# A change to a kernel

A Trainium2 kernel in Tile. Each change is traced through the code before it is run; then its result is given, and at the end why.

## The inputs

From the reference program:

~~~python
D_MODEL = 1024
BATCH = 1
SEQ = 256
DEPTH = 2
HEAD_DIM = 64
GDN_WIDTH = 3 * D_MODEL // 8
CONV_WIDTH = D_MODEL // 4
FOX_WIDTH = D_MODEL - GDN_WIDTH - CONV_WIDTH
MIX_WIDTH = GDN_WIDTH + CONV_WIDTH + FOX_WIDTH
GDN_HEADS = GDN_WIDTH // HEAD_DIM
FOX_HEADS = FOX_WIDTH // HEAD_DIM
GDN_SHORT_CONV = 4
GDN_CHUNK = 64
CONV_KERNEL = 31
FOX_BLOCK = 128
FFN_DENSE = ((8 * D_MODEL // 3 + 127) // 128) * 128
N_EXPERTS = 8
TOP_K = 2
FFN_EXPERT = 7 * D_MODEL // 2
MOE_BLOCK = 128
N_DENSE = (DEPTH + 1) // 2
N_MOE = DEPTH // 2
DEEPNORM_ALPHA = (2 * DEPTH) ** 0.25
DEEPNORM_BETA = (8 * DEPTH) ** -0.25
LN_EPS = 1e-5
NORM_EPS = 1e-6
IN_SIZES = (GDN_WIDTH, GDN_WIDTH, GDN_WIDTH, GDN_HEADS, GDN_HEADS, GDN_WIDTH,
            2 * CONV_WIDTH,
            FOX_WIDTH, FOX_WIDTH, FOX_WIDTH, FOX_HEADS)
IN_COLS = sum(IN_SIZES)
DEPTH_2 = 1
CHUNK = 64
Q_BLOCK = 128
A_HEADS = 8
A_HEAD_DIM = 64
A_WIDTH = A_HEADS * A_HEAD_DIM
IDX_HEADS = 4
IDX_DIM = 64
TOPK_MAX = 256
def setup_inputs(seed=0):
    out = dict(first_inputs(seed))
    for name, value in second_inputs(seed + 1).items():
        if name != "x":
            out[name + "_2"] = value
    return out
def setup_inputs(seed=0):
    import zlib
    import numpy as np
    out = dict(_drawn_inputs(seed))
    spreads = {}
    factors = {'gdn_norm_w': 3.026,
     'cnv_dw_b': 3.656,
     'cnv_ln_g': 3.473,
     'cnv_ln_b': 7.7,
     'ffn1_norm_2': 4.639,
     'mix_norm_2': 3.427,
     'a_q_gain_2': 8.0,
     'a_k_gain_2': 8.0,
     'ssm_lambda_re_2': 64.0,
     'ssm_lambda_im_2': 27.8,
     'ssm_log_dt_2': 30.232,
     'ssm_b_re_2': 39.816,
     'ssm_b_im_2': 40.448,
     'ssm_c_re_2': 40.36,
     'ssm_c_im_2': 39.4,
     'mem_norm_2': 8.0,
     'm_q_gain_2': 8.0,
     'm_k_gain_2': 8.0,
     'ffn2_norm_2': 7.118,
     'final_norm_2': 7.762,
     'rel_bias_2': 4.414}
    for name, (base, spread) in spreads.items():
        noise = np.random.default_rng([zlib.crc32(name.encode()), seed]).standard_normal(out[name].shape)
        drawn = base * np.exp(spread * noise) if base else spread * noise
        out[name] = jnp.asarray(drawn.astype(out[name].dtype))
    for name, factor in factors.items():
        out[name] = (out[name] * factor).astype(out[name].dtype)
    return out
~~~

## The kernel

This version passes the check below. Parts that the changes do not touch are left out, as marked.

~~~python
import math
from contextlib import ExitStack, contextmanager
import numpy as np
import concourse.bass as bass
import concourse.tile as tile
from concourse import mybir
F32 = mybir.dt.float32
F32R = mybir.dt.float32r
BF16 = mybir.dt.bfloat16
I32 = mybir.dt.int32
U32 = mybir.dt.uint32
AF = mybir.ActivationFunctionType
ALU = mybir.AluOpType
AX = mybir.AxisListType
LOGEXP, SILU, TANH = "natural_log_exp_and_others", "silu_and_others", "exp_and_others"
P = 128
D = 1024
KC = D // P
T = 256
NEG = -1.0e30
ALPHA = math.sqrt(2.0)
F1 = 2816
FE = 3584
NE = 8
# ... lines 25 to 31 left out
    same = (r // 64) == (c // 64)
# ... lines 33 to 82 left out
class Net:
    def __init__(self, ctx, tc, A, dbg=None):
# ... lines 85 to 87 left out
        E = ctx.enter_context
        self.cp = E(tc.tile_pool(name="consts", bufs=1))
        self.raw = E(tc.tile_pool(name="raw", bufs=4))
        self.wp = E(tc.tile_pool(name="wp", bufs=3))
        self.ap = E(tc.tile_pool(name="act", bufs=1))
        self.dp = E(tc.tile_pool(name="dram", bufs=1, space=bass.MemoryType.DRAM))
# ... lines 94 to 106 left out
        self.bias_t, self.places = {}, [(self.raw, "raw")] * 4
# ... lines 108 to 119 left out
    def bias(self, v):
# ... lines 121 to 125 left out
    def col1(self, n):
        o, w = OFF1[n]
        return self.p1[:, o:o + w]
# ... lines 129 to 134 left out
    def load(self, src, n=2048):
        pool, tag = self.places.pop(0)
        self.places.append((pool, tag))
        raw = pool.tile([P, 2048], F32, name="raw", tag=tag, bufs=4 if tag == "raw" else 1)
        self.nc.sync.dma_start(raw[:, :n], src)
        return raw
    def part(self, raw, o=0, m=1024):
        nc = self.nc
        wh = self.wp.tile([P, 1024], F32R, name="wh")
        nc.scalar.activation(wh[:, :m], raw[:, o:o + m], AF.Copy)
        wl = self.wp.tile([P, 1024], F32R, name="wl")
        nc.vector.tensor_tensor(wl[:, :m], raw[:, o:o + m], wh[:, :m].bitcast(F32), op=ALU.subtract)
        return wh[:, :m], wl[:, :m]
    def weights(self, src, n=2048):
        raw = self.load(src, n)
# ... lines 150 to 156 left out
    def banks(self, **tags):
        with self.tc.tile_pool(name="ps", bufs=1, space=bass.MemoryType.PSUM, reuse_waits="tile") as pool:
            self.pp, self.tags = pool, tags
            yield
    def ps(self, tag, name):
        return self.pp.tile([P, 512], F32, name=f"{tag}_{name}", tag=tag, bufs=self.tags[tag])
# ... lines 163 to 174 left out
    def proj_a(self, src, xT, tiles=2, parts=None):
        xh, xl = xT
        parts = parts or self.weights(src, 1024 * tiles)
        ps = self.ps("a", "pA").rearrange("p (t n) -> p t n", t=2)
        for t, (wh, wl) in enumerate(parts):
            wh = wh.rearrange("p (k c) -> p k c", k=8)
            wl = wl.rearrange("p (k c) -> p k c", k=8)
            for k in range(8):
                self.mm3(ps[:, t, :], wh[:, k, :], wl[:, k, :], xh[:, k, :], xl[:, k, :], k == 0, k == 7)
        return ps
    def proj_b(self, src, xT, cols=256, nk=8, parts=None):
        xh, xl = xT
        ps = self.ps("a", "pB").rearrange("p (t n) -> p t n", t=2)
        k0 = 0
        for wh, wl in parts or self.weights(src, nk * cols):
            wh = wh.rearrange("p (k c) -> p k c", c=cols)
            wl = wl.rearrange("p (k c) -> p k c", c=cols)
            n = wh.shape[1]
            for t in range(2):
                for k in range(n):
                    s = slice(t * P, t * P + P)
                    self.mm3(ps[:, t, :cols], xh[:, k0 + k, s], xl[:, k0 + k, s], wh[:, k, :], wl[:, k, :],
                             k0 + k == 0 and t == 0, k0 + k == nk - 1)
            k0 += n
        return ps
# ... lines 200 to 203 left out
        ps = self.ps("a", "pS")
# ... lines 205 to 207 left out
        ps = self.ps(tag, "pSt").rearrange("p (t n) -> p t n", t=2)
# ... lines 209 to 238 left out
        src = self.A[name]
# ... lines 240 to 244 left out
        nc.scalar.activation(out, in_, AF.Ln, bias=self.bias(eps), scale=scale)
        return nc.scalar.activation(out, out, AF.Exp, scale=-0.5)
    def sigmoid(self, t, src):
        S = self.nc.scalar
        S.activation(t, src, AF.Exp, scale=-1.0)
        S.activation(t, t, AF.Ln, bias=self.bias(1.0))
        return S.activation(t, t, AF.Exp, scale=-1.0)
    def table(self, name, after=None):
# ... lines 253 to 257 left out
    def ffn(self, fp, s1, s3, s2, xT, evac, spare=iter(())):
        nc = self.nc
        nj = F1 // 256
        acc = [self.ps("acc", f"acc{i}") for i in range(4)]
# ... lines 262 to 279 left out
        prev = None
        for j in range(nj):
# ... lines 282 to 286 left out
            prev = cur
# ... lines 288 to 294 left out
    def mixer1(self, l, x, xT):
        nc, A, ident = self.nc, self.A, self.ident
        V, S, PE = nc.vector, nc.scalar, nc.tensor
# ... lines 298 to 307 left out
        ps = self.proj_s("g", wS[l], xT, 18, mp.tile([18, T], F32, name="projs", tag="rowf"))
# ... lines 309 to 312 left out
        S.activation(ay, ay, AF.Exp, scale=-1.0)
        V.tensor_scalar(u1, ay, 1.0, None, op0=ALU.add)
        S.activation(lg, u1, AF.Ln)
        V.tensor_scalar(u1, u1, -1.0, None, op0=ALU.add)
        V.tensor_scalar(eq, u1, 0.0, None, op0=ALU.is_equal)
        V.tensor_tensor(u1, u1, eq, op=ALU.add)
        V.tensor_tensor(lg, lg, eq, op=ALU.add)
        V.reciprocal(u1, u1)
        V.tensor_tensor(lg, lg, ay, op=ALU.mult)
        V.tensor_tensor(lg, lg, u1, op=ALU.mult)
        V.scalar_tensor_tensor(y, y, 0.0, lg, op0=ALU.max, op1=ALU.add)
# ... lines 324 to 326 left out
        ps = self.ps("g", "cum").rearrange("p (t n) -> p t n", t=2)
# ... lines 328 to 338 left out
        rows = mp.tile([18, 2, T], F32R, name="rowsT")
        ps = self.ps("g", "rows")
# ... lines 341 to 350 left out
        V.tensor_tensor(kdc, gl, gc, op=ALU.subtract)
# ... lines 352 to 369 left out
        E = {}
# ... lines 371 to 471 left out
        def token_k(p):
# ... lines 473 to 476 left out
            pv = ps[:, :T].rearrange("p (t h d) -> p t h d", t=2, h=2)
# ... lines 478 to 554 left out
                pr = mp.tile([P, 6, T], F32, name="fp")
# ... lines 556 to 599 left out
        def scan():
# ... lines 601 to 604 left out
            st = None
            for j in range(4):
# ... lines 607 to 609 left out
                if j:
                    pv = self.ps("g", "ws")
# ... lines 612 to 616 left out
                if j < 3:
# ... lines 618 to 625 left out
                    st = sts[j % 2]
# ... lines 627 to 638 left out
        def conv():
# ... lines 640 to 648 left out
            dw, db = self.col1(f"dww{l}"), self.col1(f"dwb{l}")
            pc = self.ps("a", "conv").rearrange("p (c n) -> p c n", c=2)
            for c in range(2):
                for j in range(near, 31):
                    dg = mp.tile([P, P], F32, name="dgt", bufs=2)
                    S.activation(dg, ident, AF.Copy, scale=dw[:, c * 31 + j:c * 31 + j + 1])
# ... lines 655 to 675 left out
            lg_, lb_ = self.col1(f"clg{l}"), self.col1(f"clb{l}")
# ... lines 677 to 683 left out
        def gates():
            gsg = late[3]
            ps = self.proj_b(wB[l, 2], xT)
            S.activation(gate[:, :, 128:384], ps, AF.Copy)
# ... lines 688 to 691 left out
        V.tensor_copy(msc, self.col1(f"mix{l}"))
        V.tensor_scalar(msc[:, 0:3], msc[:, 0:3], self.col1(f"gnw{l}"), None, op0=ALU.mult)
        self.emit(inverse(), scan(), fox(), conv(), gates())
        mT = self.new_xT()
        for c in range(2):
            g = msc[:, 3 + c:4 + c]
            S.activation(mT[0][:, 3 + c, :], cv[:, c, :], AF.Copy, scale=g)
            V.scalar_tensor_tensor(mT[1][:, 3 + c, :], cv[:, c, :], g, mT[0][:, 3 + c, :].bitcast(F32),
                                   op0=ALU.mult, op1=ALU.subtract)
        self.split_t("f", mixed, mT, range(5, 8), gains=msc, src0=3)
        for t in range(2):
# ... lines 703 to 705 left out
            V.tensor_reduce(rs, sq.rearrange("p (h d) -> p h d", h=6), axis=AX.X, op=ALU.add)
            self.rsqrt(rs, rs, 1.0 / 64, 1e-6)
            V.tensor_tensor(sq.rearrange("p (h d) -> p h d", h=6), gate[:, t, :].rearrange("p (h d) -> p h d", h=6),
                            rs[:, :, None].to_broadcast([P, 6, 64]), op=ALU.mult)
# ... lines 710 to 712 left out
        self.split_t("g", mixed, mT, range(0, 3), gains=msc, src0=0)
        r, st = x, self.new_stats()
        for c in range(4):
            ps = self.proj_b(A["w_out"][l, c], mT)
            s = slice(c * 256, c * 256 + 256)
            V.scalar_tensor_tensor(r[:, :, s], x[:, :, s], ALPHA, ps, op0=ALU.mult, op1=ALU.add)
            for t in range(2):
                V.bn_stats(out=st[:, t, c, :], in_=r[:, t, s])
        return r, st
    def new_stats(self):
        return self.ap.tile([P, 2, 4, 6], F32, name="bnst")
    def moments(self, r, st, n):
        nc = self.nc
        mv, rs = self.ap.tile([P, 2, 2], F32, name="bnmv"), self.ap.tile([P, 2], F32, name="bnrs")
        for t in range(2):
            nc.vector.bn_aggr(out=mv[:, t, :], in_=st[:, t, :n, :])
        self.normed = self.rsqrt(rs, mv[:, :, 1], 1.0, 1e-5)
        return mv, rs
    def layer_norm_T(self, tp, tag, r, st, rows, name, n=4, z_="lnz", bufs=4):
        V, S = self.nc.vector, self.nc.scalar
        g, b = self.col1(name + "g"), self.col1(name + "b")
        mv, rs = self.moments(r, st, n)
        hi, lo = xT = self.new_xT()
        for h in range(2):
            s = slice(h * 512, h * 512 + 512)
            for t in range(2):
                V.tensor_scalar(r[:, t, s], r[:, t, s], mv[:, t, 0:1], rs[:, t:t + 1], op0=ALU.subtract, op1=ALU.mult)
        for k in range(0, 8, 2):
            ps = self.ps(tag, "tr").rearrange("p (k t n) -> p k t n", k=2, t=2)
            for i in range(2):
                for t in range(2):
                    self.nc.tensor.transpose(ps[:, i, t, :], r[:, t, (k + i) * P:(k + i) * P + P], self.ident)
            z = tp.tile([P, 2, T], F32, name="lnz", tag=z_, bufs=bufs)
            S.activation(z[:, 0, :], ps[:, 0].rearrange("p t n -> p (t n)"), AF.Identity, scale=g[:, k:k + 1], bias=b[:, k:k + 1])
            V.tensor_scalar(z[:, 1, :], ps[:, 1].rearrange("p t n -> p (t n)"), g[:, k + 1:k + 2], b[:, k + 1:k + 2],
# ... lines 748 to 757 stand in the diff
        mv, rs = self.ap.tile([P, 2, 2], F32, name="bnmv"), self.ap.tile([P, 2], F32, name="bnrs")
        self.table(LOGEXP, nc.scalar.activation(rs, st[:, :, 0, 0], AF.Copy))
        for t in range(2):
            nc.vector.bn_aggr(out=mv[:, t, :], in_=st[:, t, :2, :])
        self.rsqrt(rs, mv[:, :, 1], 1.0, 1e-5)
        for t in range(2):
            nc.vector.scalar_tensor_tensor(r[:, t, :], r[:, t, :], mv[:, t, 0:1], rows[:, 0, :], op0=ALU.subtract, op1=ALU.mult)
            nc.vector.scalar_tensor_tensor(r[:, t, :], r[:, t, :], rs[:, t:t + 1], rows[:, 1, :], op0=ALU.mult, op1=ALU.add)
        return r
    def to_T(self, tag, x):
        xT = self.new_xT()
        self.split_t(tag, x, xT, range(8))
        return xT
    def residual_ffn1(self, fp, l, x, xT, spare):
        A, nc = self.A, self.nc
        r, st = x, self.new_stats()
        def evac(t, h, ps):
            s = slice(h * 512, h * 512 + 512)
            nc.vector.scalar_tensor_tensor(r[:, t, s], x[:, t, s], ALPHA, ps, op0=ALU.mult, op1=ALU.add)
# ... lines 777 to 783 stand in the diff
        ps = self.proj_s("t", A["router"], xT, NE, fp.tile([NE, T], F32, name="projs", tag="oh", bufs=2))
        lg = fp.tile([P, 2, NE], F32, name="lg")
        V.tensor_copy(lg, ps)
        sel, gt = fp.tile([P, 2, NE], F32, name="sel"), fp.tile([P, 2, NE], F32, name="gt")
        iota = self.C["iota"]
        m8, f8, o2 = fp.tile([P, 2, 8], F32, name="m8"), fp.tile([P, 2, 2], F32, name="f8"), fp.tile([P, 2, 2, NE], F32, name="oh8")
        i8 = fp.tile([P, 2, 8], U32, name="i8")
# ... lines 791 to 794 left out
        V.tensor_tensor(o2, iota[:, None, None, :NE].to_broadcast([P, 2, 2, NE]), f8[:, :, :, None].to_broadcast([P, 2, 2, NE]), op=ALU.is_equal)
        V.tensor_tensor(sel, o2[:, :, 0], o2[:, :, 1], op=ALU.add)
        ps = self.ps("t", "pos").rearrange("p (t n) -> p t n", t=2)
        for t in range(2):
            if t:
                PE.matmul(ps[:, t, :NE], self.ones, sel[:, 0, :], start=True, stop=False, skip_group_check=True)
            PE.matmul(ps[:, t, :NE], self.C["strict"], sel[:, t, :], start=not t, stop=True, skip_group_check=True)
# ... lines 802 to 807 stand in the diff
            V.tensor_tensor(xl[:, t, :], x[:, t, :], xh[:, t, :].bitcast(F32), op=ALU.subtract)
        poss, gts = fp.tile([P, 2, NE], F32, name="poss"), fp.tile([P, 2, NE], F32, name="gts")
        cnt, rank, perm = fp.tile([P, NE], F32, name="cnt"), fp.tile([P, NE], F32, name="rank"), fp.tile([P, NE, NE], F32, name="perm")
        ids, idi, w2 = fp.tile([P, NE], F32, name="ids"), fp.tile([P, NE], I32, name="idi"), fp.tile([P, 2, NE, NE], F32, name="permw")
        def to_slots(dst, src):
            V.tensor_tensor(w2, src[:, :, None, :].to_broadcast([P, 2, NE, NE]), perm[:, None].to_broadcast([P, 2, NE, NE]), op=ALU.mult)
            V.tensor_reduce(dst, w2, axis=AX.X, op=ALU.add)
        def slots():
            pc = self.ps("t", "cnt")
            for t in range(2):
                PE.matmul(pc[:, :NE], self.ones, sel[:, t, :], start=t == 0, stop=t == 1)
            V.tensor_copy(cnt, pc[:, :NE])
            key = fp.tile([P, NE], F32, name="key")
            V.scalar_tensor_tensor(key, cnt, 8.0, iota[:, :NE], op0=ALU.mult, op1=ALU.subtract)
            V.memset(key[:, 0:1], 1.0e6)
            V.tensor_tensor(perm, key[:, None, :].to_broadcast([P, NE, NE]), key[:, :, None].to_broadcast([P, NE, NE]), op=ALU.is_gt)
            V.tensor_reduce(rank, perm, axis=AX.X, op=ALU.add)
            V.tensor_tensor(perm, iota[:, :NE, None].to_broadcast([P, NE, NE]), rank[:, None, :].to_broadcast([P, NE, NE]), op=ALU.is_equal)
            V.tensor_tensor(w2[:, 0], perm, iota[:, None, :NE].to_broadcast([P, NE, NE]), op=ALU.mult)
            V.tensor_reduce(ids, w2[:, 0], axis=AX.X, op=ALU.add)
            V.tensor_copy(idi, ids)
            to_slots(poss, pos)
        eid = {}
        def expert(s):
            if not s:
                return None
            if s not in eid:
                eid[s] = nc.values_load(idi[0:1, s:s + 1], engines=[mybir.EngineType.SP], min_val=0, max_val=NE - 1,
                                        skip_runtime_bounds_check_because="a sum of 0..7 over a row of a permutation matrix")
            return eid[s]
        def of(name, s, *at):
            a, e = A[name], expert(s)
            if e is None:
# ... lines 841 to 843 left out
        def gather(u, g):
            src = pos if u == (0,) else poss
            o = oh[u] = fp.tile([P, 2, P], F32R, name="oh", bufs=2)
            w = P // len(u)
            for t in range(2):
                for i, s in enumerate(u):
                    V.tensor_scalar(o[:, t, i * w:i * w + w], iota[:, :w], src[:, t, s:s + 1], None, op0=ALU.is_equal)
            if len(u) == 1:
                g += [fp.tile([P, 8, P], F32R, name=f"xe{c}", tag=f"xe{c}{u[0] % 2}") for c in "hl"]
# ... lines 853 to 869 stand in the diff
        def up(u, b, xe):
            pp = []
            for nm in ("moe_w1", "moe_w3"):
                ps = self.ps("a", "up")
                k0 = 0
                for c in range(2):
# ... lines 876 to 882 left out
                    raw = [self.load(of(nm, s, b, c)) for s in u]
                    for k in range(4):
                        for r, w in zip(half, raw):
                            PE.matmul(ps[r], xe[0][:, k0, r], w[:, k * 512:k * 512 + 512], start=k0 == 0, stop=k0 == 7, skip_group_check=True)
                        k0 += 1
                pp.append(ps)
            s = fp.tile([P, 512], F32, name="mos", bufs=2)
            self.last = S.activation(s, pp[0], AF.Silu)
            V.tensor_tensor(s, s, pp[1], op=ALU.mult)
            return s
        def down(u, b, s, py):
            pt = self.ps("t", "hT")
            for i in range(4):
                PE.transpose(pt[:, i * P:i * P + P], s[:, i * P:i * P + P], ident)
            ptv = pt.rearrange("p (k n) -> p k n", k=4)
            if len(u) == 1:
                hh, hl = fp.tile([P, 4, P], F32R, name="moh", bufs=2), fp.tile([P, 4, P], F32R, name="mol", bufs=2)
                S.activation(hh, ptv, AF.Copy)
                V.tensor_tensor(hl, ptv, hh.bitcast(F32), op=ALU.subtract)
            else:
                hf = fp.tile([P, 4, P], F32, name="mof", tag="moh", bufs=2)
                S.activation(hf, ptv, AF.Copy)
            k = 0
            for c in range(2):
                if len(u) == 1:
                    for wh, wl in self.weights(of("moe_w2", u[0], 2 * b + c)):
                        for h in range(2):
                            hs = slice(h * 512, h * 512 + 512)
                            self.mm3(py[h], hh[:, k, :], hl[:, k, :], wh[:, hs], wl[:, hs], b == 0 and k == 0, b == 6 and k == 3)
                        k += 1
                    continue
                raw = [self.load(of("moe_w2", s, 2 * b + c)) for s in u]
                for j in range(2):
                    for h in range(2):
                        for r, w in zip(half, raw):
# ... lines 918 to 924 stand in the diff
                S.activation(yh[:, hs], py[h], AF.Copy, scale=gp)
                V.scalar_tensor_tensor(yl[:, hs], py[h], gp, yh[:, hs].bitcast(F32), op0=ALU.mult, op1=ALU.subtract)
            for t in range(2):
                for h in range(2):
                    hs = slice(h * 512, h * 512 + 512)
                    pc = self.ps("t", "comb")
# ... lines 931 to 936 stand in the diff
            pt = self.ps("t", "ohT")
            for t in range(2):
                PE.transpose(pt[:, t * P:t * P + P], ohf[:, t, :], ident)
            S.activation(ohT, pt[:, :T].rearrange("p (t n) -> p t n", t=2), AF.Copy)
            pt = self.ps("t", "gp")
            for r, s in zip(half if len(u) == 2 else (slice(0, P),), u):
                for t in range(2):
                    PE.matmul(pt[r, 0:1], ohf[:, t, r], src[:, t, s:s + 1], start=t == 0, stop=t == 1, skip_group_check=True)
            V.tensor_copy(gp, pt[:, 0:1])
            return ohT, gp
# ... lines 947 to 950 left out
        xe, back = {u: [] for u in full + pairs}, {}
# ... lines 952 to 957 left out
        V.tensor_tensor(g[:, 0], m8[:, :, 1], m8[:, :, 0], op=ALU.subtract)
        self.table(SILU, S.activation(g[:, 1], g[:, 0], AF.Exp))
        V.tensor_scalar(g[:, 2], g[:, 1], 1.0, None, op0=ALU.add)
        V.reciprocal(g[:, 2], g[:, 2])
        V.tensor_tensor(g[:, 3], g[:, 1], g[:, 2], op=ALU.mult)
        for t in range(2):
            V.tensor_scalar(gt[:, t, :], o2[:, t, 0], g[:, 2, t:t + 1], None, op0=ALU.mult)
            V.scalar_tensor_tensor(gt[:, t, :], o2[:, t, 1], g[:, 3, t:t + 1], gt[:, t, :], op0=ALU.mult, op1=ALU.add)
        to_slots(gts, gt)
# ... lines 967 to 973 stand in the diff
            if prev[1] == 6:
                combine(py.pop(prev[0]), *back[prev[0]])
# ... lines 976 to 981 stand in the diff
            next(steps, None)
            if prev is not None:
                behind()
            next(steps, None)
            if b == 0:
# ... lines 987 to 1011 stand in the diff
            with self.tc.For_i(0, NE, 1) as e:
                one = fp.tile([P, 2, NE], F32, name="one")
                V.tensor_scalar(one[:, 0, :], iota[:, :NE], ecur, None, op0=ALU.is_equal)
                V.tensor_scalar(ecur, ecur, 1.0, None, op0=ALU.add)
                pe, ge = fp.tile([P, 2], F32, name="pe"), fp.tile([P, 2], F32, name="ge")
                for dst, src in ((pe, pos), (ge, gt)):
                    for t in range(2):
                        V.tensor_tensor(one[:, 1, :], one[:, 0, :], src[:, t, :], op=ALU.mult)
                        V.tensor_reduce(dst[:, t:t + 1], one[:, 1, :], axis=AX.X, op=ALU.add)
                o2, oT2 = fp.tile([P, 2, P], F32, name="o2", tag="xel0"), fp.tile([P, 2, P], F32, name="oT2", tag="xel1")
                pt, pg = self.ps("t", "o2"), self.ps("t", "g2")
                for t in range(2):
                    V.tensor_scalar(o2[:, t, :], iota, pe[:, t:t + 1], None, op0=ALU.is_equal)
                    PE.transpose(pt[:, t * P:t * P + P], o2[:, t, :], ident)
                    PE.matmul(pg[:, 0:1], o2[:, t, :], ge[:, t:t + 1], start=t == 0, stop=t == 1)
                V.tensor_copy(oT2, pt[:, :T].rearrange("p (t n) -> p t n", t=2))
                g2 = fp.tile([P, 1], F32, name="g2")
                V.tensor_copy(g2, pg[:, 0:1])
                x2 = fp.tile([P, 8, P], F32, name="x2", tag="xeh0")
                for k in range(8):
                    pg = self.ps("t", "g2")
# ... lines 1033 to 1039 stand in the diff
                    for nm in ("moe_w1", "moe_w3"):
                        ps = self.ps("a", "up2")
                        for c in range(2):
                            w = self.raw.tile([P, 2048], F32, name="raw")
                            nc.sync.dma_start(w, A[nm][bass.ds(e, 1), b, c].rearrange("o p n -> (o p) n"))
                            for k in range(4):
                                PE.matmul(ps, x2[:, 4 * c + k, :], w[:, k * 512:k * 512 + 512], start=c + k == 0, stop=c + k == 4)
                        pp.append(ps)
                    s2 = fp.tile([P, 512], F32, name="mos", bufs=2)
# ... lines 1049 to 1051 left out
                    for i in range(4):
                        PE.transpose(pt[:, i * P:i * P + P], s2[:, i * P:i * P + P], ident)
                    h2 = fp.tile([P, 4, P], F32, name="h2", tag="moh", bufs=2)
                    V.tensor_copy(h2, pt.rearrange("p (k n) -> p k n", k=4))
                    for c in range(2):
                        w = self.raw.tile([P, 2048], F32, name="raw")
                        nc.sync.dma_start(w, A["moe_w2"][bass.ds(e, 1), 2 * b + c].rearrange("o p n -> (o p) n"))
                        for h in range(2):
                            py = self.ps("a", "y2")
                            hs = slice(h * 512, h * 512 + 512)
                            for k in range(2):
                                PE.matmul(py, h2[:, 2 * c + k, :], w[:, k * 1024 + h * 512:k * 1024 + h * 512 + 512], start=k == 0, stop=k == 1)
                            if b + c == 0:
                                V.tensor_scalar(y2[:, hs], py, g2, None, op0=ALU.mult)
                            else:
                                V.scalar_tensor_tensor(y2[:, hs], py, g2, y2[:, hs], op0=ALU.mult, op1=ALU.add)
                for t in range(2):
                    for h in range(2):
                        hs = slice(h * 512, h * 512 + 512)
# ... lines 1071 to 1077 stand in the diff
        ss = tp.tile([P, 2], F32, name="rmss", bufs=2)
        xn = tp.tile([P, 2, D], F32, name="rmsx", **kw)
        for t in range(2):
            nc.scalar.activation(xn[:, t, :], x[:, t, :], AF.Square, accum_out=ss[:, t:t + 1])
        last = self.rsqrt(ss, ss, 1.0 / D, 1e-6)
        if silu:
            self.table(SILU, last)
        for t in range(2):
            nc.vector.tensor_scalar(xn[:, t, :], x[:, t, :], ss[:, t:t + 1], None, op0=ALU.mult)
        xT = self.new_xT()
        self.split_t(ps, xn, xT, range(8), gains=gains)
        return xT
    def ffn2(self, fp, i, x, xT=None):
        A, nc = self.A, self.nc
        xT = xT or self.rms_T("a", fp, x, self.col2(f"f{i}n"), silu=True)
# ... lines 1093 to 1099 left out
    def norm_heads(self, tp, ps, n, gain, out, tag="g", sq="nhsq"):
        nc = self.nc
        w = n * T
        pv = ps.rearrange("p c t -> p (c t)")
        sq = tp.tile([P, 512], F32, name=sq, bufs=2)
        nc.scalar.activation(sq[:, :w], pv, AF.Square)
        p2 = self.ps(tag, "nh")
        nc.tensor.matmul(p2[:, :w], self.C["one64"], sq[:, :w], start=True, stop=True)
        last = self.rsqrt(sq[:, :w], p2[:, :w], 1.0 / 64, 1e-6)
        nc.vector.scalar_tensor_tensor(out, pv, gain, sq[:, :w], op0=ALU.mult, op1=ALU.mult)
        return last
    def discretize(self):
        nc, A = self.nc, self.A
        V, S = nc.vector, nc.scalar
# ... lines 1114 to 1121 left out
        with self.tc.issue_after(self.normed.ins):
            S.activation(dt, c2("ldt"), AF.Exp)
        V.tensor_tensor(t1, lr, dt, op=ALU.mult)
        S.activation(self.mag, t1, AF.Exp)
        V.tensor_tensor(th, li, dt, op=ALU.mult)
# ... lines 1127 to 1137 left out
        with self.tc.issue_after(S.activation(sn, r, AF.Sin).ins):
            self.table(SILU, S.activation(cs, t1, AF.Sin))
        am, ai, den, fr, fi = (sm(f"s5_{i}") for i in range(8, 13))
        V.tensor_tensor(am, self.mag, cs, op=ALU.mult)
        V.tensor_scalar(am, am, -1.0, None, op0=ALU.add)
        V.tensor_tensor(ai, self.mag, sn, op=ALU.mult)
        V.tensor_tensor(t1, lr, lr, op=ALU.mult)
        V.tensor_tensor(t2, li, li, op=ALU.mult)
        V.tensor_tensor(den, t1, t2, op=ALU.add)
        V.reciprocal(den, den)
        V.tensor_tensor(t1, am, lr, op=ALU.mult)
        V.tensor_tensor(t2, ai, li, op=ALU.mult)
        V.tensor_tensor(fr, t1, t2, op=ALU.add)
        V.tensor_tensor(fr, fr, den, op=ALU.mult)
        V.tensor_tensor(t1, ai, lr, op=ALU.mult)
        V.tensor_tensor(t2, am, li, op=ALU.mult)
        V.tensor_tensor(fi, t1, t2, op=ALU.subtract)
        V.tensor_tensor(fi, fi, den, op=ALU.mult)
        self.s5 = cs, sn, fr, fi
    def keep(self, tp):
        t = tp.tile([P, 1024], F32, name="kept")
# ... lines 1159 to 1161 left out
    def keep_mem(self, tp, **kw):
        t = tp.tile([P, 1024], F32, name="keptm", **kw)
        self.mkT, self.mv = t[:, :512].rearrange("p (c t) -> p c t", c=2), t[:, 512:].rearrange("p (t n) -> p t n", t=2)
        return t
    def memory_load(self, fp, tags):
        mT = [fp.tile([P, 8, T], F32R, name="memT", tag=t) for t in tags]
        for i in range(2):
# ... lines 1169 to 1180 stand in the diff
        nc, A, ident = self.nc, self.A, self.ident
        V, S, PE = nc.vector, nc.scalar, nc.tensor
        kept = self.keep(tp)
        c2 = self.col2
        mem, xn = tp.tile([P, 2, D], F32, name="mem"), tp.tile([P, D], F32, name="memsq")
        nc.gpsimd.dma_start(mem, A["mem"])
        ss = tp.tile([P, 2], F32, name="memss")
        for t in range(2):
            S.activation(xn, mem[:, t, :], AF.Square, accum_out=ss[:, t:t + 1])
# ... lines 1190 to 1192 left out
        for t in range(2):
            V.tensor_scalar(mem[:, t, :], mem[:, t, :], ss[:, t:t + 1], None, op0=ALU.mult)
        yield
        mT = tuple(tp.tile([P, 8, T], F32R, name=f"memT{i}") for i in range(2))
        for k in range(0, 8, 2):
            self.split_t("a", mem, mT, range(k, k + 2), gains=c2("men"), src0=k)
            yield
        self.memd = [self.dp.tile([P, 8, T], F32R, name=f"memd{i}") for i in range(2)]
        for i in range(2):
            nc.gpsimd.dma_start(self.memd[i], mT[i])
# ... lines 1203 to 1206 left out
        ps = self.ps("a", "bv")
        PE.matmul(ps[:8, :], rb, bk, start=True, stop=True)
# ... lines 1209 to 1211 left out
        nc.gpsimd.dma_start(bass.AP(tensor=self.biasd.tensor, offset=self.biasd.offset, ap=[[400, 8], [8 * 400 + 1, 16], [1, 384]]),
                            bv[:, None, :384].to_broadcast([8, 16, 384]))
        yield
        bre, bim = (c2(n).rearrange("p (s c) -> p s c", c=16) for n in ("bre", "bim"))
        frb, fib = (f[:, :, None].to_broadcast([P, 8, 16]) for f in (fr, fi))
# ... lines 1217 to 1220 left out
        for i, (p, q, op) in enumerate(((bre, bim, ALU.subtract), (bim, bre, ALU.add))):
# ... lines 1222 to 1226 left out
        for i in range(2):
            for hf in range(2):
                ps = self.ps("a", "bbT")
                PE.transpose(ps[:, :P], bb[:, i, 4 * hf:4 * hf + 4].rearrange("p s g c -> p (s g c)"), ident)
# ... lines 1231 to 1245 left out
        while n < T:
# ... lines 1247 to 1251 left out
            V.tensor_tensor(cn, e1[:, :, 0:1], e2[:, :, 0:1], op=ALU.subtract)
            V.scalar_tensor_tensor(sn_, ch, 2.0, sh, op0=ALU.mult, op1=ALU.mult)
            m = n - 1
            cb, sb = cn.to_broadcast([P, 8, m]), sn_.to_broadcast([P, 8, m])
            for dst, p, q, op in ((ct, cb, sb, ALU.subtract), (stb, sb, cb, ALU.add)):
# ... lines 1257 to 1263 left out
        self.kept = self.dp.tile([P, 1024], F32, name="kept")
        nc.gpsimd.dma_start(self.kept, kept)
    def mixer2(self, x):
        nc, A, ident = self.nc, self.A, self.ident
        V, S, PE = nc.vector, nc.scalar, nc.tensor
        mp, c2 = self.mp, self.col2
        nc.gpsimd.dma_start(self.keep(mp), self.kept)
        nc.gpsimd.dma_start(self.keep_mem(mp), self.memk)
        xT = self.rms_T("g", mp, x, c2("mxn"))
        wA = A["w2_in_a"]
        half = (slice(0, 64), slice(64, 128))
        def mm(out, lhsT, rhs, start=True, stop=True, **kw):
            PE.matmul(out, lhsT, rhs, start=bool(start), stop=bool(stop), skip_group_check=True, **kw)
# ... lines 1277 to 1282 left out
        ps = self.proj_a(wA[2], xT)
        S.activation(us, ps, AF.Copy)
        ps = self.proj_a(wA[0], xT)
        S.activation(ki, ps[:, 0, :], AF.Copy)
        self.norm_heads(mp, ps[:, 1:2, :], 1, c2("akg"), ka)
        ps = self.proj_a(wA[1], xT)
        S.activation(qi, ps, AF.Copy)
        ps = self.proj_s("g", A["w2_in_s"], xT, 68, mp.tile([68, T], F32, name="projs"))
# ... lines 1291 to 1321 left out
        def states():
            for hf in range(2):
                py = self.ps("f", "ssy")
# ... lines 1325 to 1387 left out
        def memory(t):
# ... lines 1389 to 1395 left out
            pv = [q.rearrange("p (h n) -> p h n", h=2) for q in pp]
# ... lines 1397 to 1413 left out
        def attend(t):
# ... lines 1415 to 1444 left out
            pv = po.rearrange("p (c n) -> p c n", c=4)
# ... lines 1446 to 1454 left out
        def branch(lhs, src, evac):
            parts = self.weights(src)
            for t in range(2):
                for h in range(2):
                    ts, hs = slice(t * P, t * P + P), slice(h * 512, h * 512 + 512)
                    acc = self.ps("f", "br")
# ... lines 1461 to 1486 left out
        mT = None
        for h in range(2):
            hs = slice(h * 512, h * 512 + 512)
            acc = [self.ps("g", "br") for _ in range(2)]
# ... lines 1491 to 1500 left out
            mT = mT or self.new_xT()
# ... lines 1502 to 1508 left out
    def finish(self, tp, x, out):
        nc = self.nc
        rows = tp.tile([P, 2, D], F32, name="rows")
# ... lines 1512 to 1514 left out
        for t in range(2):
            nc.scalar.activation(y[:, t, :], x[:, t, :], AF.Square, accum_out=ss[:, t:t + 1])
            self.rsqrt(ss[:, t:t + 1], ss[:, t:t + 1], 1.0 / D, 1e-6)
            nc.vector.scalar_tensor_tensor(y[:, t, :], x[:, t, :], ss[:, t:t + 1], rows[:, 0, :], op0=ALU.mult, op1=ALU.mult)
# ... lines 1519 to 1543 left out
def pack_first(I):
# ... lines 1545 to 1564 left out
    for n in ("mix0", "mix1", "ffn0"):
# ... lines 1566 to 1573 left out
    out["router"] = pack_b(I["moe_router"][0], NE)[0]
    for n in ("moe_w1", "moe_w3"):
        w = I[n][0].reshape(NE, 2, 4, P, 7, 512).transpose(0, 4, 1, 3, 2, 5)
        out[n] = np.ascontiguousarray(w).reshape(NE, 7, 2, P, 2048)
# ... lines 1578 to 1582 left out
def pack_second(I):
# ... lines 1584 to 1588 left out
    out["mem"] = np.ascontiguousarray(I["mem_2"][0].reshape(2, P, D).transpose(1, 0, 2))
# ... lines 1590 to 1611 left out
def build(tc, A, out):
    with ExitStack() as ctx:
        net = Net(ctx, tc, A)
        nc = tc.nc
        def pool(name):
            return tc.tile_pool(name=name, bufs=1, reuse_waits="tile")
        x = net.ap.tile([P, 2, D], F32, name="x")
        nc.sync.dma_start(x, A["x"])
        with net.banks(a=2, g=4, f=2), pool("mix0") as net.mp:
            r, st = net.mixer1(0, x, net.to_T("g", x))
        with net.banks(a=4, acc=4), pool("ffn0") as fp:
            rows = net.load_rows(fp.tile([P, 2, D], F32, name="rows"), "ln_mix", 0, 2)
            xT = net.layer_norm_T(fp, "a", r, st, rows, "mix0")
            r, st = net.residual_ffn1(fp, 0, r, xT, net.prepare2(fp))
        with net.banks(a=2, g=4, f=2), pool("mix1") as net.mp:
            rows = net.load_rows(net.mp.tile([P, 2, D], F32, name="rows", tag="lb"), "ln_ffn", 0, 2)
            xT = net.layer_norm_T(net.mp, "g", r, st, rows, "ffn0", 2, "sg", 3)
# ... lines 1629 to 1636 stand in the diff
            net.memory_keys(fp, *mem)
        with net.banks(a=4, acc=4), pool("ffn1") as fp:
            x = net.ffn2(fp, 1, x, xT)
        with net.banks(a=2, g=4, f=2), pool("mix2") as net.mp:
            x = net.mixer2(x)
        with net.banks(a=4, acc=4), pool("ffn2") as fp:
            x = net.ffn2(fp, 2, x)
            net.finish(fp, x, out)
def kernel(**inputs):
    import concourse.bacc as _bacc
    from concourse.bass_utils import run_bass_kernel_spmd as _run
    I = {k: np.asarray(v) for k, v in inputs.items()}
# ... lines 1649 to 1652 left out
    for name, a in arrays.items():
        a = np.ascontiguousarray(a)
        feeds[f"in_{name}_dram"] = a
        A[name] = nc.dram_tensor(f"in_{name}_dram", a.shape, mybir.dt.from_np(a.dtype), kind="ExternalInput").ap()
# ... lines 1657 to 1661 left out
~~~

## The check

Each version is built for the chip and then run in the instruction-level simulator with its race detector on. The run must end, and the outputs must be finite and agree with the reference within bounds. A version can fail by a data race, a semaphore race, a deadlock, NaN or inf, wrong values, a read of memory that it has not written, or a refusal by the build. The simulator fills memory that was never written with NaN and refuses most reads of bytes that still belong to an earlier tile. Tile gives a tile its slot at its first write; tiles of one tag take their slots in the order in which the code first writes them, while other ready work may be reordered; a deadlock over slots is found when the kernel is built. The race detector takes semaphore waits and drains, with what follows from them, as order. Queue order serves between TensorE's matmuls and transposes, except in the row-tile case below; on another engine it does not order a compute instruction's write after an earlier compute instruction's read, whatever the distance. It also counts as data races, when nothing orders them, two engines on one PSUM bank and 32-partition quadrant, reads included; two matmuls from different row tiles of one tiling mode into one bank and quadrant; and two Pool instructions in which different Q7 cores both read or both write the same 16 partitions, the cores being counted from each operand's start partition. A wait on an engine's compute instruction covers its earlier compute instructions. Most reads of SBUF or PSUM bytes last written under another tensor's name are refused, padding included.

## Change 1, to the kernel above

~~~diff
--- before.py
+++ after.py
@@ -748,10 +748,11 @@
                             op0=ALU.mult, op1=ALU.add)
             S.activation(hi[:, k:k + 2, :], z, AF.Copy)
             last = V.tensor_tensor(lo[:, k:k + 2, :], z, hi[:, k:k + 2, :].bitcast(F32), op=ALU.subtract)
-        with self.tc.issue_after(last.ins):
-            for t in range(2):
-                for i, op in enumerate((ALU.mult, ALU.add)):
-                    V.tensor_tensor(r[:, t, :], r[:, t, :], rows[:, i], op=op)
+        if rows is not None:
+            with self.tc.issue_after(last.ins):
+                for t in range(2):
+                    for i, op in enumerate((ALU.mult, ALU.add)):
+                        V.tensor_tensor(r[:, t, :], r[:, t, :], rows[:, i], op=op)
         return xT
     def layer_norm_x(self, r, st, rows):
         nc = self.nc
@@ -777,7 +778,7 @@
             nc.vector.bn_stats(out=st[:, t, h, :], in_=r[:, t, s])
         self.ffn(fp, lambda j: A["ffn_w1"][j], lambda j: A["ffn_w3"][j], lambda j: A["ffn_w2"][j], xT, evac, spare)
         return r, st
-    def moe(self, fp, x, xT):
+    def moe(self, fp, x, xT, rows):
         nc, A, ident = self.nc, self.A, self.ident
         V, S, PE = nc.vector, nc.scalar, nc.tensor
         half = (slice(0, 64), slice(64, 128))
@@ -802,6 +803,7 @@
         pos = fp.tile([P, 2, NE], F32, name="pos")
         V.scalar_tensor_tensor(pos, ps[:, :, :NE], 1.0, sel, op0=ALU.add, op1=ALU.mult)
         V.tensor_scalar(pos, pos, -1.0, None, op0=ALU.add)
+        gain, shift = self.col1("mix1g"), self.col1("mix1b")
         xh, xl = fp.tile([P, 2, D], F32R, name="xtokh"), fp.tile([P, 2, D], F32R, name="xtokl")
         for t in range(2):
             S.activation(xh[:, t, :], x[:, t, :], AF.Copy)
@@ -853,17 +855,18 @@
             else:
                 g += [fp.tile([P, 8, P], F32, name="xef")]
             for k in range(0, 8, 2):
-                pg = self.ps("t", "gat").rearrange("p (a k n) -> p a k n", a=2, k=2)
+                pg = self.ps("t", "gat")[:, :T].rearrange("p (k n) -> p k n", k=2)
                 for j in range(2):
                     for a, src in enumerate((xh, xl)):
                         for t in range(2):
-                            PE.matmul(pg[:, a, j, :], src[:, t, (k + j) * P:(k + j) * P + P], o[:, t],
-                                      start=t + a + j == 0, stop=t == 1, skip_group_check=True)
-                S.activation(g[0][:, k:k + 2, :], pg[:, 0], AF.Copy)
+                            PE.matmul(pg[:, j, :], src[:, t, (k + j) * P:(k + j) * P + P], o[:, t],
+                                      start=t + a + j == 0, stop=a + t == 2, skip_group_check=True)
+                z = fp.tile([P, 2, P], F32, name="gz", bufs=2) if len(u) == 1 else g[0][:, k:k + 2, :]
+                for j in range(2):
+                    last = S.activation(z[:, j, :], pg[:, j, :], AF.Identity, scale=gain[:, k + j:k + j + 1], bias=shift[:, k + j:k + j + 1])
                 if len(u) == 1:
-                    self.last = V.tensor_copy(g[1][:, k:k + 2, :], pg[:, 1])
-                else:
-                    self.last = V.tensor_tensor(g[0][:, k:k + 2, :], g[0][:, k:k + 2, :], pg[:, 1], op=ALU.add)
+                    S.activation(g[0][:, k:k + 2, :], z, AF.Copy)
+                    self.last = V.tensor_tensor(g[1][:, k:k + 2, :], z, g[0][:, k:k + 2, :].bitcast(F32), op=ALU.subtract)
                 if k == 6 and u != (0,):
                     back[u] = places(u)
                 yield
@@ -918,7 +921,10 @@
                             PE.matmul(py[h][r], hf[:, k, r], w[:, j * 1024 + h * 512:j * 1024 + h * 512 + 512],
                                       start=b == 0 and k == 0, stop=b == 6 and k == 3, skip_group_check=True)
                     k += 1
-        def combine(py, ohT, gp):
+        st = self.new_stats()
+        def stats(t, h):
+            V.bn_stats(out=st[:, t, h, :], in_=acc[:, t, h * 512:h * 512 + 512])
+        def combine(py, ohT, gp, last=False):
             yh, yl = fp.tile([P, 2, D], F32R, name="y").rearrange("p a n -> a p n")
             for h in range(2):
                 hs = slice(h * 512, h * 512 + 512)
@@ -931,6 +937,8 @@
                     PE.matmul(pc, ohT[:, t, :], yh[:, hs], start=True, stop=False)
                     PE.matmul(pc, ohT[:, t, :], yl[:, hs], start=False, stop=True)
                     V.tensor_tensor(acc[:, t, hs], acc[:, t, hs], pc, op=ALU.add)
+                    if last:
+                        stats(t, h)
         def places(u):
             ohf, src = oh[u].bitcast(F32), gt if u == (0,) else gts
             ohT, gp = fp.tile([P, 2, P], F32R, name="ohT", bufs=3), fp.tile([P, 1], F32, name="gp", bufs=3)
@@ -967,7 +975,18 @@
         back[full[0]] = places(full[0])
         acc = x
         with self.tc.issue_after(self.last.ins):
-            V.tensor_scalar(acc, x, ALPHA, None, op0=ALU.mult)
+            for t in range(2):
+                V.scalar_tensor_tensor(acc[:, t, :], x[:, t, :], ALPHA, rows[:, 0], op0=ALU.mult, op1=ALU.mult)
+                V.scalar_tensor_tensor(acc[:, t, :], rows[:, 1], ALPHA, acc[:, t, :], op0=ALU.mult, op1=ALU.add)
+        cap, mxf, mxi = fp.tile([P, NE], F32, name="cap"), fp.tile([P, 1], F32, name="mxf"), fp.tile([P, 1], I32, name="mxi")
+        def overflow():
+            V.tensor_scalar(cap, rank, 3.5, 64.0, op0=ALU.is_lt, op1=ALU.mult)
+            V.tensor_scalar(cap, cap, 64.0, None, op0=ALU.add)
+            V.tensor_tensor(pos, pos, cap[:, None, :].to_broadcast([P, 2, NE]), op=ALU.subtract)
+            V.tensor_tensor(cap, cnt, cap, op=ALU.subtract)
+            V.tensor_reduce(mxf, cap, axis=AX.X, op=ALU.max)
+            V.tensor_scalar(mxf, mxf, 0.0, None, op0=ALU.max)
+            V.tensor_copy(mxi, mxf)
         prev, py, steps = None, {}, iter(())
         def behind():
             down(*prev[:3], py[prev[0]])
@@ -976,6 +995,8 @@
         for n, (u, b) in enumerate(order):
             if n == 1:
                 self.places = [(fp, f"early{i}") for i in range(EARLY)] + [(fp, "rows"), (self.ap, "xTh"), (self.ap, "xTl")] + self.places
+            if n == 4:
+                overflow()
             if n in begin:
                 steps = gather(begin[n], xe[begin[n]])
             s = up(u, b, xe[u])
@@ -987,25 +1008,13 @@
                 py[u] = [self.ps("y", "y0"), self.ps("y", "y1")]
             prev = (u, b, s)
         down(*prev, py[prev[0]])
-        self.places = [(fp, "early2"), (fp, "early3")]
-        mem = self.memory_load(fp, ("early0", "early1"))
+        free = [i for i in self.places if i[1].startswith("early")]
+        self.places = free[:2]
+        mem = self.memory_load(fp, [i[1] for i in free[2:4]])
         self.places = [(self.raw, "raw")] * 4
-        combine(py[prev[0]], *back[prev[0]])
-        st = self.new_stats()
-        def stats():
-            for t in range(2):
-                for h in range(2):
-                    V.bn_stats(out=st[:, t, h, :], in_=acc[:, t, h * 512:h * 512 + 512])
-        cap, mxf, mxi = fp.tile([P, NE], F32, name="cap"), fp.tile([P, 1], F32, name="mxf"), fp.tile([P, 1], I32, name="mxi")
-        V.tensor_scalar(cap, rank, 3.5, 64.0, op0=ALU.is_lt, op1=ALU.mult)
-        V.tensor_scalar(cap, cap, 64.0, None, op0=ALU.add)
-        V.tensor_tensor(pos, pos, cap[:, None, :].to_broadcast([P, 2, NE]), op=ALU.subtract)
-        V.tensor_tensor(cap, cnt, cap, op=ALU.subtract)
-        V.tensor_reduce(mxf, cap, axis=AX.X, op=ALU.max)
-        V.tensor_scalar(mxf, mxf, 0.0, None, op0=ALU.max)
-        V.tensor_copy(mxi, mxf)
+        combine(py[prev[0]], *back[prev[0]], last=True)
+        mem = self.memory_products(mem)
         most = nc.values_load(mxi[0:1, 0:1], min_val=0, max_val=T)
-        stats()
         with self.tc.If(most > 0):
             ecur = fp.tile([P, 1], F32, name="ecur")
             V.memset(ecur, 0.0)
@@ -1033,7 +1042,7 @@
                     for i in range(4):
                         src = (xh, xl)[i // 2].bitcast(F32)
                         PE.matmul(pg[:, :P], src[:, i % 2, k * P:k * P + P], o2[:, i % 2, :], start=i == 0, stop=i == 3)
-                    V.tensor_copy(x2[:, k, :], pg[:, :P])
+                    V.tensor_scalar(x2[:, k, :], pg[:, :P], gain[:, k:k + 1], shift[:, k:k + 1], op0=ALU.mult, op1=ALU.add)
                 y2 = fp.tile([P, D], F32, name="y2", tag="y")
                 for b in range(7):
                     pp = []
@@ -1071,7 +1080,8 @@
                         py = self.ps("a", "y2")
                         PE.matmul(py, oT2[:, t, :], y2[:, hs], start=True, stop=True)
                         V.tensor_tensor(acc[:, t, hs], acc[:, t, hs], py, op=ALU.add)
-                stats()
+                for i in range(4):
+                    stats(i // 2, i % 2)
         return acc, st, mem
     def rms_T(self, ps, tp, x, gains, silu=False, **kw):
         nc = self.nc
@@ -1169,12 +1179,13 @@
             self.nc.gpsimd.dma_start(mT[i], self.memd[i])
         raw = [self.load(self.A[n]) for n in ("mem_k", "mem_v")]
         return mT, raw, [self.part(raw[0]), self.part(raw[0], 1024), self.part(raw[1])]
-    def memory_keys(self, fp, mT, raw, parts):
+    def memory_products(self, mem):
+        mT, raw, parts = mem
+        return self.proj_a(None, mT, parts=parts[:2]), self.proj_b(None, mT, parts=[parts[2], self.part(raw[1], 1024)])
+    def memory_keys(self, fp, ps, pv):
         kept = self.keep_mem(fp, tag="y")
-        ps = self.proj_a(None, mT, parts=parts[:2])
         self.table(SILU, self.norm_heads(fp, ps, 2, self.col2("mkg"), self.mkT.rearrange("p c t -> p (c t)"), "y", "mos"))
-        ps = self.proj_b(None, mT, parts=[parts[2], self.part(raw[1], 1024)])
-        self.nc.scalar.activation(self.mv, ps, AF.Copy)
+        self.nc.scalar.activation(self.mv, pv, AF.Copy)
         self.memk = self.dp.tile([P, 1024], F32, name="memk")
         self.nc.gpsimd.dma_start(self.memk, kept)
     def prepare2(self, tp):
@@ -1629,8 +1640,8 @@
             r, st = net.mixer1(1, r, xT)
         with net.banks(a=2, y=4, t=2), pool("moe") as fp:
             rows = net.load_rows(fp.tile([P, 2, D], F32, name="rows"), "ln_mix", 2, 2)
-            xT = net.layer_norm_T(fp, "t", r, st, rows, "mix1", z_="mos", bufs=2)
-            r, st, mem = net.moe(fp, r, xT)
+            xT = net.layer_norm_T(fp, "t", r, st, None, "mix1", z_="mos", bufs=2)
+            r, st, mem = net.moe(fp, r, xT, rows)
             rows = net.load_rows(fp.tile([P, 2, D], F32, name="rows"), "ln_ffn", 2, 2)
             x = net.layer_norm_x(r, st, rows)
             xT = net.rms_T("t", fp, x, net.col2("f1n"), tag="xtokh")
~~~

### Trace

1. The hunks in diff order.
- `layer_norm_T`: the in-place gain and shift on `r` is skipped when `rows` is None.
- `moe` takes `rows`. `gain` and `shift` are per-partition columns of `p1`.
- `gather`: `pg` shrinks from four 128-column groups to two in one bank of tag "t". A new tile `gz` (bufs 2) appears, with ACT Identity using scale and bias. `self.last` is now set only for single-expert units.
- `new_stats` moves ahead of `combine`, and `combine(last=True)` issues `bn_stats` per half.
- `acc` is formed from `x` and `rows`. The cap arithmetic becomes `overflow()`, called at n == 4.
- The tail: `free` picks tags of `self.places`. `memory_products` runs two projections into PSUM tag "a" ahead of `tc.If`.
- In the If body, `x2` gets gain and shift, and the stats calls become a loop.
- `memory_keys` now receives the two PSUM tiles.
- `build` passes None to the norm and `rows` to `moe`.

2. Arithmetic of the deferred affine. `r` leaves the norm as the plain normalized z. The router still uses `xT`, built from `S.activation(z[:, 0, :], ..., scale=g..., bias=b...)`, so routing is unchanged. The residual is `acc = (x*ALPHA)*rows[:, 0]`, then `rows[:, 1]*ALPHA + acc`, which equals ALPHA*(z*g + b). That matches the old product. Slots without a token now gather 0 and become `shift`. Is that harmful? Those columns of `o` are zero, so `ohT` rows are zero and `gp`, formed by a matmul against `ohf`, is 0. Finite values times 0 close it. The same holds for `x2` with `g2`.

3. The PSUM group in `gather`. For each k: j=0 runs (a,t) = (0,0), (0,1), (1,0), (1,1), and `start=t + a + j == 0` is true only for the first. The Trainium skill's PSUM page states that a first matmul clears the bits of the whole bank over the written quadrants, and that a later matmul without the flag overwrites where the bit is clear. So j=1, a=0, t=0 overwrites columns 128 to 255 and the next three add. `stop=a + t == 2` falls on the last of each j. Both `xh` and `xl` parts are now summed in PSUM, so the removed add is accounted for.

4. The evacuation. `S.activation(z[:, j, :], pg[:, j, :], AF.Identity, scale=gain[...], bias=shift[...])` uses [P,1] operands, as `layer_norm_T` already does with `g` and `b` of the same name. The feature on the partitions of `pg[:, j]` is block k+j, and `gain[:, k + j:k + j + 1]` is that block. For one expert, `g[0]` takes the rounded copy and `g[1]` takes z minus it. For a pair, z is the slice of `xef`, written directly. `self.last` is stale after pair gathers; its printed consumer, `with self.tc.issue_after(self.last.ins)`, stands before the loop, after gather (0,) has set it to a Vector instruction. No fault in the printed lines.

5. `rows` lifetime. Its reads now end at the two `scalar_tensor_tensor` per t, before the loop. The tag "rows" is reused as a load place only from `if n == 1`. Those loads wait for the Vector reads, which need only `x`, `xh`/`xl` work and the gather. No cycle forms here.

6. `overflow()` at n = 4 subtracts `cap` from `pos` in place. Who reads `pos` later? `gather` reads it only for u == (0,), and `back[full[0]] = places(full[0])` needs that gather's `oh` before the loop. `poss` comes from `to_slots(poss, pos)` in `slots()`. `to_slots(gts, gt)` stands before the loop and needs `perm`, so `slots()` ran earlier, and `rank` and `cnt` are written. The remaining reader is the For body, which wants the reduced `pos`. Closed.

7. The stats. The last `combine` adds to `acc[:, t, hs]` and then calls `stats(t, h)`. All four (t, h) are covered with 512 columns each, into `st[:, t, h, :]`, and `layer_norm_x` reads `:2`. The `bnst` tile is first written after the older one's readers. The loop in the For body covers i = 0..3, giving (0,0), (0,1), (1,0), (1,1). Closed.

8. `free`. The list is rotated by `pop(0)`/`append`, so its early entries come in least-recently-used order. The old code named early0 to early3, so at least four are expected. `free[:2]` serve the two raw loads and `free[2:4]` the two `memT` tiles, each 8 KiB per partition as before. No overlap between the pairs.

9. `memory_products`. In the moe stage the banks are `net.banks(a=2, y=4, t=2)`, eight in all. `proj_a` opens `self.ps("a", "pA")` and `proj_b` opens `self.ps("a", "pB")`. Both tiles are returned unread. Slots of tag "a" after this line: pA holds one, pB the other, none free. Their first readers are in `memory_keys`: the Square of `norm_heads` for pA, and `activation(self.mv, pv, AF.Copy)` for pB. That call comes after `moe` has returned.

10. What lies between? `with self.tc.If(most > 0)` holds `ps = self.ps("a", "up2")` twice per b, and later `self.ps("a", "y2")`. On b = 0 with `moe_w1`, the first matmul into up2 needs a third slot of a two-slot tag. The body is scheduled at build whatever `most` would be at run time.

11. Could the scheduler lift the readers of pA and pB ahead of the If? The Square writes `sq`, a tile of tag "mos" (`sq="mos"` in the call). The If body also writes a "mos" tile, `s2`, earlier in code, and tiles of one tag are first written in code order. So the Square waits behind `s2`, and `s2` needs the up2 products. The pB reader writes `self.mv`, part of `kept` with `tag="y"`. The body's `y2` is also `tag="y"` and comes first, and `y2` is computed from `py`, again tag "a". Both releases therefore wait on the up2 allocation, which waits on a release. The cycle is closed on both slots, and an If body cannot be interleaved with outside work in any case.

12. Was the old order free of this? There `proj_a` and `proj_b` ran inside `memory_keys`, after the If, so neither "a" slot was held across the body. The change to the tail is what creates the cycle.

13. Weighing. The affine move, the PSUM accumulation, the reuse of `rows`, the early `overflow` and the stats all close. The two "a" tiles held across an If body that itself needs "a" do not. This is independent of input and schedule, and it is met when the slots are assigned, before any simulation. The forecast is a slot deadlock found while the kernel is built.

Verdict before the run: it deadlocks (chance of passing: 3 in 100).

### Result

The version deadlocked.

~~~text
DeadlockException: Deadlock detected!
Tile a_up2_12717 (needed by I-12626, BassTileConditionalBlock from kernel.py::1018) is waiting for a slot of tag 'a' of pool 'ps' (bufs=2); all of that tag's slots are held by a_pA_12510, a_pB_12563.
If the tiles on a line above must be live at the same time, raise bufs= for their tag or give some of them another tag.
  line 1669, in kernel: with tile.TileContext(nc, schedule_with_timeline_sim=True) as tc:
~~~

## Trying a fix

Steps 9 to 12 found this fault. `a_pA_12510` and `a_pB_12563` are the unread products of `memory_products`. They hold both slots (`bufs=2`) of tag 'a' in pool 'ps', while `a_up2_12717`, needed by the conditional block I-12626, waits for one. The products need slots outside tag 'a'.

~~~diff
--- before.py
+++ after.py
@@ -173,8 +173,8 @@
         for g in gens:
             self.weave(g)
-    def proj_a(self, src, xT, tiles=2, parts=None):
+    def proj_a(self, src, xT, tiles=2, parts=None, tag="a"):
         xh, xl = xT
         parts = parts or self.weights(src, 1024 * tiles)
-        ps = self.ps("a", "pA").rearrange("p (t n) -> p t n", t=2)
+        ps = self.ps(tag, "pA").rearrange("p (t n) -> p t n", t=2)
         for t, (wh, wl) in enumerate(parts):
             wh = wh.rearrange("p (k c) -> p k c", k=8)
@@ -183,7 +183,7 @@
                 self.mm3(ps[:, t, :], wh[:, k, :], wl[:, k, :], xh[:, k, :], xl[:, k, :], k == 0, k == 7)
         return ps
-    def proj_b(self, src, xT, cols=256, nk=8, parts=None):
+    def proj_b(self, src, xT, cols=256, nk=8, parts=None, tag="a"):
         xh, xl = xT
-        ps = self.ps("a", "pB").rearrange("p (t n) -> p t n", t=2)
+        ps = self.ps(tag, "pB").rearrange("p (t n) -> p t n", t=2)
         k0 = 0
         for wh, wl in parts or self.weights(src, nk * cols):
@@ -1182,5 +1182,6 @@
     def memory_products(self, mem):
         mT, raw, parts = mem
-        return self.proj_a(None, mT, parts=parts[:2]), self.proj_b(None, mT, parts=[parts[2], self.part(raw[1], 1024)])
+        ps = self.proj_a(None, mT, parts=parts[:2], tag="y")
+        return ps, self.proj_b(None, mT, parts=[parts[2], self.part(raw[1], 1024)], tag="y")
     def memory_keys(self, fp, ps, pv):
         kept = self.keep_mem(fp, tag="y")
~~~

After the last `combine`, the four PSUM slots of tag "y" can all come free. The two products take two, and `nh` in `memory_keys` takes a third. The printed If body draws PSUM only from "a" and "t", so up2 and y2 find slots. Banks stay at eight and SBUF is unchanged. The remaining risk is a tag in the left-out lines 1049 to 1051, or a second fault in the gather or tail that the build stop hid. A pass is likely. Chance of passing: 86 in 100.

The patched version passed the check.

The run confirms that moving both products to tag "y" removes the deadlock and that the left-out lines 1049 to 1051 do not spoil it; the patched version was not run on a chip. The patch cures the fault and keeps all of change 1, giving up only two "y" slots across the If. "The products need slots outside tag 'a'" is too strong: calling `memory_products` after the block would also do, at the price of the early products.

## Why change 1 failed

The case turns on one rule: a PSUM tile keeps its slot until its last reader, so a tile whose reader cannot be scheduled ahead of a Tile `If` takes that slot away from the whole body. The message names the waiter and the holders, and the block is scheduled as one unit whatever `most` is at run time. Before change 1 the projections ran inside `memory_keys`, after the block, so they held nothing across it.

On a chip. The build stops while the instructions are being ordered, so no program exists and nothing reaches a chip.

The trace in hindsight. Steps 9 to 11 decided it, and they hold. The message bears out steps 9 and 10; step 11's "mos" and "y" order fits the code, but the message does not name it. Step 8 rested partly on a guess: "at least four are expected" is inferred from the old names early0 to early3, while the value of `EARLY` and the definition of `order`, which fixes how far the rotation in `load` has gone, are not printed. The patched version keeps those lines and those of steps 2 to 7, and it passed with them together; no run tested any of these hunks alone.

To carry over. When work is moved ahead of a Tile `If`, count for each tag, in PSUM or SBUF, the slots that stay held by tiles whose readers come after the block, and check that enough slots of that tag are still free for the body's own tiles.
